# A change to a kernel

A Trainium2 kernel in raw Bass. Each change is traced through the code before it is run; then its result is given, and at the end why.

## The inputs

From the reference program:

~~~python
D_MODEL = 1024
BATCH = 1
SEQ = 2048
DEPTH = 1
DEC_BATCH = 8
DEC_SEQ = 4
PAST_LEN = 2048
PAGE_SIZE = 128
C_CONV = 512
CONV_W = 31
N_HEADS = 8
N_KV_HEADS = 4
HEAD_DIM = 64
Q_PER_KV = N_HEADS // N_KV_HEADS
ATTN_W = N_HEADS * HEAD_DIM
N_IDX_HEADS = 8
IDX_DIM = 64
TOPK_MAX = 256
Q_BLOCK = 128
N_GROUPS = 4
EXP_PER_GROUP = 8
N_EXPERTS = N_GROUPS * EXP_PER_GROUP
EXPERT_TOP_K = 2
D_EXPERT = 256
MOE_BLOCK = 128
DN_ALPHA = (2 * DEPTH) ** 0.25
DN_BETA = (8 * DEPTH) ** -0.25
LN_EPS = 1e-5
SPLIT_SIZES = (C_CONV, C_CONV, N_HEADS * HEAD_DIM, N_KV_HEADS * HEAD_DIM, N_KV_HEADS * HEAD_DIM,
               N_IDX_HEADS * IDX_DIM, IDX_DIM, N_IDX_HEADS, 2 * D_MODEL)
N_IN = sum(SPLIT_SIZES)
SPLIT_POINTS = tuple(np.cumsum(SPLIT_SIZES)[:-1].tolist())
kernel_name = 'hybrid_conformer_dsa_hmoe_step'
~~~

The reference program's inputs, by name, type and shape:

~~~text
x_prompt: float32 [1, 2048, 1024]
x_sample: float32 [8, 4, 1024]
cache_k: float32 [1, 160, 128, 4, 64]
cache_v: float32 [1, 160, 128, 4, 64]
cache_kidx: float32 [1, 160, 128, 64]
state_conv: float32 [1, 8, 30, 512]
page_table: int32 [8, 16]
w_in: float32 [1, 1024, 4680]
b_in: float32 [1, 4680]
conv_w: float32 [1, 31, 512]
conv_b: float32 [1, 512]
conv_ln_g: float32 [1, 512]
conv_ln_b: float32 [1, 512]
w_conv_out: float32 [1, 512, 1024]
w_attn_out: float32 [1, 512, 1024]
w_out: float32 [1, 1024, 1024]
ln1_g: float32 [1, 1024]
ln1_b: float32 [1, 1024]
router_group_w: float32 [1, 1024, 4]
router_group_b: float32 [1, 4]
router_expert_w: float32 [1, 1024, 32]
router_expert_b: float32 [1, 32]
w_gate: float32 [1, 32, 1024, 256]
w_up: float32 [1, 32, 1024, 256]
w_down: float32 [1, 32, 256, 1024]
ln2_g: float32 [1, 1024]
ln2_b: float32 [1, 1024]
~~~

## The kernel

This version passes the check below. Parts that the changes do not touch are left out, as marked.

~~~python
from contextlib import ExitStack
import concourse.bass as bass
from concourse import mybir
F32 = mybir.dt.float32
I32 = mybir.dt.int32
ALU = mybir.AluOpType
ACT = mybir.ActivationFunctionType
AX = mybir.AxisListType
P = 128
D = 1024
KD = D // P
T = 2048
DB, DS = 8, 4
S = DB * DS
TT = T + S
# ... lines 16 to 20 left out
NH, NKV, HD = 8, 4, 64
# ... lines 22 to 32 left out
        self.eng, self.sem, self.count = eng, sem, 0
# ... lines 34 to 47 left out
class Phase:
# ... lines 49 to 58 left out
    def sb(self, name, shape, dt=F32):
        return self.ctx.enter_context(self.nc.sbuf_tensor(self.tag + name, shape, dt))
    def ps(self, name, shape, dt=F32):
        return self.ctx.enter_context(self.nc.psum_tensor(self.tag + "ps_" + name, shape, dt))
    def sem(self, name):
        self.sems.append(self.nc.alloc_semaphore(self.tag + name))
        return self.sems[-1]
# ... lines 66 to 111 left out
EARLY_TILES = [2, 3, 4, 5, 6, 7]
# ... lines 113 to 115 left out
EARLY_COL = {t: 3 * g + i for g, tiles in enumerate(EARLY_GROUPS) for i, t in enumerate(tiles)}
# ... lines 117 to 125 left out
    at = 0
    for first, each, points, last in ((EARLY_AT, 2, ((0, 0), (0, 1), (1, 1)), NE_STEPS),
                                      (LATER_AT, 1, ((0, 0), (0, 1), (1, 0), (1, 1), (2, 0), (2, 1)), len(STEPS))):
# ... lines 129 to 166 left out
def front(nc, c, arena, early, edges, kT, kiT, later, wi_tok):
# ... lines 168 to 170 left out
    with Phase(nc, "p_") as ph:
# ... lines 172 to 198 left out
        row, rowf, partf = vs_mem[:, 2 * P - 8:2 * P], vs_mem[:, 2 * P - 16:2 * P - 8], vs_mem[:, 2 * P - 17:2 * P - 16]
# ... lines 200 to 224 left out
        both = ph.ps("kvw", [P, 2, 512])
# ... lines 226 to 228 left out
        x_loaded = [ph.sem(f"x_loaded{j}") for j in range(9)]
        vec_zero, vec_loaded, vec_turned, vec_kept, pages_loaded, part_made, s_chain = (
            ph.sem(n) for n in ("vec_zero", "vec_loaded", "vec_turned", "vec_kept", "pages_loaded", "part_made", "chain"))
        turned, x_hi_done, x_kept, acc_full, acc_kept, w_hi_done, glu_done, conv_done = (
            ph.sem(n) for n in ("turned", "x_hi_done", "x_kept", "acc_full", "acc_kept", "w_hi_done", "glu_done", "conv_done"))
        h_loaded, h_turned, h_kept, u_ready, u_turned, u_kept, keys_loaded = (
# ... lines 235 to 249 left out
        def part(q):
            half, i, n = PARTS[q]
            width = width_of(half)
            mem = uh_mem[:, i * 4 * width:(i + 1) * 4 * width] if half else glu_mem[:, 0:4 * width]
            return half, width, conv[:, :, i * width:(i + 1) * width], mem.rearrange("p (b t) -> p b t", b=CB)
# ... lines 255 to 265 left out
        with ph.block() as block:
            @block.sync
            def _(sp):
                w_in = c.inp["w_in"][0].rearrange("(k p) n -> p k n", p=P)
                def weights(n):
# ... lines 271 to 411 left out
                def turn(half, j):
                    i = 2 * (8 * half + j)
                    n = rows_in(half, j)
                    pe.wait_ge(x_loaded[j], 16 * (half + 1 if j < 8 else 1))
                    if half and j == 0:
                        pe.wait_ge(scaled, 2)
                    for h in range(2):
                        if i + h >= 4:
                            pe.wait_ge(x_kept, i + h - 3)
                        for k in range(4):
                            f = (4 * h + k) * P
                            m = nc.tensor.transpose(turn_bank[(i + h) % 4][:, k * P:k * P + n], xt[0:n, j, f:f + P], c.ident[0:n, 0:n])
                        m.then_inc(turned, 1)
# ... lines 425 to 569 left out
                def turn(half, j):
                    i, n = 2 * (8 * half + j), rows_in(half, j)
                    for h in range(2):
                        act.wait_ge(turned, i + h + 1)
                        if half:
                            act.wait_ge(acc_full, chunks_before(NS - 1) + (1 if j < 4 else 2))
                        nc.scalar.copy(x_hi[:, 4 * h:4 * h + 4, j * P:j * P + n], turn_bank[(i + h) % 4].rearrange("p (k t) -> p k t", k=4)[:, :, 0:n]).then_inc(x_hi_done, 1)
# ... lines 577 to 722 left out
            def _(dve):
                ch = Chain(dve, s_chain)
                def turn(half, j):
                    i, n = 2 * (8 * half + j), rows_in(half, j)
                    for h in range(2):
                        dve.wait_ge(x_hi_done, i + h + 1)
                        at = slice(j * P, j * P + n)
                        nc.vector.tensor_tensor(x_lo[:, 4 * h:4 * h + 4, at], turn_bank[(i + h) % 4].rearrange("p (k t) -> p k t", k=4)[:, :, 0:n],
                                                x_hi[:, 4 * h:4 * h + 4, at].bitcast(F32), ALU.subtract).then_inc(x_kept, 1)
                def tables():
# ... lines 733 to 807 left out
                def early_sum(i):
                    t, m, a, b = STEPS[i]
                    row = row_of(t)[:, a:b]
# ... lines 811 to 825 left out
                    if m == 3 and b == (t + 1) * P:
                        row, lowest, most, col = row_of(t), e_lowest, e_most, EARLY_COL[t]
# ... lines 828 to 947 left out
    def __init__(self, ph, n, rows=P):
        self.low, self.width, self.mid, self.count, self.step, self.high, self.top, self.need = (
            ph.sb(f"th_{x}", [rows, n]) for x in ("low", "width", "mid", "count", "step", "high", "top", "need"))
# ... lines 951 to 966 left out
    ch.link(nc.vector.tensor_scalar(sure, score, high, None, ALU.is_gt, ALU.add, accum_out=need))
# ... lines 968 to 980 left out
PACE = [0, 0, 0, 8, 8, 8, 8, 8, 12, 12, 16, 14, 14, 12, 0, 0]
PLACES = [(), (1,), (1, 3), (0, 1, 3), (0, 1, 2, 3), (0, 1, 2, 3, 4)]
def choice_steps():
    for t, first, each in ((7, 0, 1), (4, 5, 2), (14, 6, 2), (15, 9, 2), (5, 12, 2), (2, 24, 1), (3, 30, 2)):
# ... lines 985 to 1003 left out
def background(g, i):
    t, part = g // 4, g % 4
    first, last = PACE[t] * part // 4, PACE[t] * (part + 1) // 4
# ... lines 1007 to 1009 left out
    at = sum(PACE[:t]) + first + places.index(i)
    return at % PIECES, at // PIECES
def dotted_in(g):
    for q, first in enumerate(DOTS_FROM):
# ... lines 1014 to 1019 left out
        self.scores, self.dots, self.turns, self.halves = {}, {}, {}, {}
        turn, half = 0, 0
# ... lines 1022 to 1083 left out
def attend_prompt(nc, c, early, edges, kT, kiT, later, wi_tok):
    at = Counts()
    with Phase(nc, "q_") as ph:
# ... lines 1087 to 1107 left out
        step = ph.sb("step", [P, 2])
# ... lines 1109 to 1143 left out
        with ph.block() as block:
            @block.sync
            def _(sp):
                def load_qi(j):
                    last = len(cuts(seek_length(j - 2), 512)) - 1
# ... lines 1149 to 1205 left out
                def turn(g, x):
                    t = g // 4
                    pe.wait_ge(exp_done, 2 * g + x + 1)
                    for a, b in cuts(blocks(t), 4):
                        n = at.turns[g, x, a // 4]
                        bank_free(n)
                        for k in range(a, b):
                            m = nc.tensor.transpose(ps_t[n % 3][:, (k - a) * P:(k - a + 1) * P], sm[:, g % 2, x, k * P:(k + 1) * P], c.ident[:])
                        m.then_inc(t_full, 1)
# ... lines 1215 to 1277 left out
            def _(act):
# ... lines 1279 to 1305 left out
                def exp(g, x):
# ... lines 1307 to 1311 left out
                    row = sm[:, g % 2, x, 0:length(t)]
# ... lines 1313 to 1371 left out
            def _(dve):
                ch = Chain(dve, v_chain)
                def sums(j, m, half, heads=(0, 1)):
# ... lines 1375 to 1381 left out
                    row = sc_row(j)[:, a:b]
# ... lines 1383 to 1391 left out
                def bracket(j):
                    n = seek_length(j)
                    row = sc_row(j)[:, 0:n]
# ... lines 1395 to 1460 left out
                def early_choice(t, stage):
                    n, at_t = (t + 1) * P, slice(EARLY_COL[t], EARLY_COL[t] + 1)
                    row = early_row(early, t) if t in EARLY_TILES else later_row(later, t)
# ... lines 1464 to 1483 left out
                for g in range(NSLOT):
                    t, nxt = g // 4, (g + 1) // 4
                    last, here = (dotted_in(g - 1) if g else None), dotted_in(g)
# ... lines 1487 to 1576 left out
    at = [c.late[:, i * D:(i + 1) * D] for i in (0, 1, 2, 3, 4, 6, 7)]
# ... lines 1578 to 1581 left out
    pool.indirect_dma_start(dst, None, k_rows, bass.IndirectOffsetOnAxis(ap=c.row4[:, t, b:b + 1], axis=0)).then_inc(c.k_loaded[u % KR], 16)
class SampleQueries:
    def __init__(self, c):
        at = c.late[:, 5 * D:6 * D]
# ... lines 1586 to 1604 left out
CHUNKS = [(i * 512, 512) for i in range(4)] + [(2048, DS)]
SLOTS = 16
LQ = LS // 4
NG, NE, EPG, F = 4, 32, 8, 256
NL = NG + NE
NTL = NT + 1
CT = 4
HB = P // CT
NHB = (2 * TT - NE) // HB + NE
NBLK = (NHB + CT - 1) // CT
# ... lines 1615 to 1652 left out
        self.wide = ph.sb("wide", [P, 2 * LS])
# ... lines 1654 to 1659 left out
def prepare(nc, c, mem, y_s, room, branch_weights, first):
    with Phase(nc, "n_") as ph:
# ... lines 1662 to 1671 left out
        part = ph.sb("part", [S, 1], I32)
# ... lines 1673 to 1676 left out
        dot_banks = ph.ps("D", [P, 2, 512])
# ... lines 1678 to 1700 left out
        with ph.block() as block:
# ... lines 1702 to 1745 left out
            def _(pe):
                def index_turn(k):
# ... lines 1748 to 1752 left out
                    for i in range(4):
                        at = (4 * m + i) * 2 * HD
                        last = nc.tensor.transpose(pI[k % 2][:, i * P:(i + 1) * P], index_keys_of(2 * g + b // 2)[:, b % 2, at:at + 2 * HD], c.ident[:])
# ... lines 1756 to 1792 left out
                def turn(u):
                    pe.wait_ge(k_loaded[u % KR], 16 * (u // KR + 1))
                    for gh in range(2):
                        e = 2 * u + gh
                        if e >= 5:
                            pe.wait_ge(kept[(e - 5) % 2], (e - 5) // 2 + 1)
                        elif e >= 3:
                            pe.wait_ge(i_kept[e - 3], 8)
                        for s in range(4):
                            k = s * 2 * P + gh * P
                            m = nc.tensor.transpose(ptk[e % 5][:, s * P:(s + 1) * P], kk[u % KR][:, k:k + P], c.ident[:])
                        m.then_inc(turned, 1)
# ... lines 1805 to 1892 left out
            def _(dve):
# ... lines 1894 to 1917 left out
                def weights():
# ... lines 1919 to 1986 left out
def mix(nc, c, mem, y_s, room, wc, wa, branch_weights, first, logits, pk):
    NB = T // 512
    items = [ORDER[4 * b:4 * b + 4] if b < LAST_BLOCK else ORDER[4 * b:] for b in range(NB)]
    with Phase(nc, "x2_") as ph:
# ... lines 1991 to 2008 left out
        x1 = c.late[:, 6 * D:8 * D].rearrange("p (i d) -> p i d", i=2)
# ... lines 2010 to 2026 left out
        top, negmax, total, part = ph.sb("top", [P, 2, len(CHUNKS)]), ph.sb("negmax", [P, 2]), ph.sb("total", [P, 2]), ph.sb("part", [P, NKV])
# ... lines 2028 to 2030 left out
        pX, pS = ph.ps("X", [P, 512]), ph.ps("S", [P, 512])
        o_weights, affine, made, x_loaded = (ph.sem(n) for n in ("o_weights", "affine", "made", "x_loaded"))
        x1_stored = [ph.sem(f"x1_stored{i}") for i in range(2)]
        ab_full, m_done, c_full, c_kept, var_ready, rstd_ready, x1_ready, x_full, x_kept, r_full, r_kept, s_chain = (
# ... lines 2035 to 2059 left out
        with ph.block() as block:
            @block.sync
            def _(sp):
# ... lines 2063 to 2066 left out
                def gate(b, f):
# ... lines 2068 to 2193 left out
            def _(pe):
# ... lines 2195 to 2317 left out
                def turn(n, h):
                    r = rows_of(ORDER[n])
                    if h == 0:
                        pe.wait_ge(x1_ready, n + 1)
                        if n:
                            pe.wait_ge(r_kept, n)
                        if n == 8:
                            pe.wait_ge(mask_used, 7)
                    else:
                        pe.wait_ge(x_kept, 2 * n + (1 if turned_into(n, 1) is pX else 0))
                    for k in range(4):
                        m = nc.tensor.transpose(turned_into(n, h)[:, k * P:k * P + r], x1[0:r, n % 2, (4 * h + k) * P:(4 * h + k + 1) * P], c.ident[0:r, 0:r])
                    m.then_inc(x_full, 1)
                def route(n):
                    r = rows_of(ORDER[n])
                    if n == 0:
                        pe.wait_ge(first.r_weights, 32)
                    pe.wait_ge(x_kept, 2 * n + 2)
                    for k in range(KD):
                        m = nc.tensor.matmul(pX[0:r, 0:NL], x1T[:, k, 0:r], wr[:, k, :], start=(k == 0), stop=(k == KD - 1))
                    m.then_inc(r_full, 1)
# ... lines 2339 to 2373 left out
            def _(act):
                def sample(pos):
# ... lines 2376 to 2383 left out
                    if step_of(TURN_AT, (5, 5), pos):
# ... lines 2385 to 2390 left out
                        else:
                            nc.scalar.copy(pT[:, 4 * t:4 * t + 4, :], pS[:].rearrange("p (s r) -> p s r", s=4)).then_inc(p_kept, 1)
                    if step_of(OT_AT, (1, 1), pos):
                        g = step_of(OT_AT, (1, 1), pos)[0]
                        act.wait_ge(so_turned, 2 * g + 2)
                        for x in range(2):
                            half = slice(x * HD, (x + 1) * HD)
                            src = pS[half, 0:P].rearrange("d (b k x q) -> d x k b q", b=4, k=CB, x=2)[:, x]
                            nc.scalar.copy(oT_s[half, :, 16 * g:16 * g + 16].rearrange("d k (b q) -> d k b q", b=4), src).then_inc(so_kept, 1)
                    if pos == GATES_AT:
                        act.wait_ge(gs_turned, 4)
                        nc.scalar.copy(gates_s, pB[0]).then_inc(gs_kept, 1)
                def round_weights(k):
                    if k == 0:
                        act.wait_ge(first.wo_loaded, 16)
                    nc.scalar.copy(wo_hi[:, k], wo_raw[:, k]).then_inc(wo_hi_done, 1)
                def round_up(b, f):
                    act.wait_ge(m_done, 8 * b + f + 1)
                    nc.scalar.copy(mT_hi[:, f], raw[:, f % 2]).then_inc(m_hi_done, 1)
                def keep(n, h):
# ... lines 2411 to 2414 left out
                    nc.scalar.copy(x1T[:, 4 * h:4 * h + 4, 0:r], turned_into(n, h).rearrange("p (k t) -> p k t", k=4)[:, :, 0:r]).then_inc(x_kept, 1)
# ... lines 2416 to 2438 left out
            def _(dve):
# ... lines 2440 to 2442 left out
                def end_search():
# ... lines 2444 to 2446 left out
                    dve.sem_inc(edges_ready, 1)
                def tally():
# ... lines 2449 to 2453 left out
                    dve.sem_inc(tallied, 1)
                def choose():
# ... lines 2456 to 2460 left out
                    dve.sem_inc(parts_masked, 1)
                def mask_chunk(g, i):
# ... lines 2463 to 2468 left out
                    dve.sem_inc(mask_used, 1)
                    if i == 4:
                        nc.vector.tensor_scalar(negmax[:, g:g + 1], top[:, g, i:i + 1], -SM_SCALE, None, ALU.mult).then_inc(max_ready, 1)
                def normalise(g):
# ... lines 2473 to 2481 left out
                    dve.sem_inc(so_ready, 1)
                def sample(pos):
                    for r in rounds_at(pos):
                        dve.wait_ge(counted, r + 1)
                        search_round(ch, nc.vector, th, [(0, 1, SIGNS_LEFT, ALU.is_le)])
                        dve.sem_inc(mid_ready, 1)
# ... lines 2488 to 2509 left out
                def logit(n):
# ... lines 2511 to 2513 left out
                    nc.vector.tensor_tensor(logits[0:r, t, :], pX[0:r, 0:NL], rb[0:r], ALU.add).then_inc(r_kept, 1)
                n = 0
                for b in range(NB):
# ... lines 2517 to 2540 left out
                    for m, t in enumerate(items[b]):
# ... lines 2542 to 2550 left out
                        dve.wait_ge(x_loaded, 16 * (n + 1))
# ... lines 2552 to 2556 left out
                        dve.sem_inc(c_kept, 1)
# ... lines 2558 to 2576 left out
                        dve.sem_inc(x1_ready, 1)
# ... lines 2578 to 2599 left out
def pick(ch, nc, logits, pk, wk, a, b, stage):
# ... lines 2601 to 2603 left out
    if stage == 0:
# ... lines 2605 to 2608 left out
        for g in range(NG):
            part = slice(g * EPG, (g + 1) * EPG)
            ch.mark(nc.vector.tensor_tensor(el[:, :, part], le[:, :, part], goh[:, :, g:g + 1].to_broadcast([P, n, EPG]), ALU.add))
        ch.sync()
    else:
        x = stage - 1
        ch.link(nc.vector.tensor_reduce(pk.tops[:, x, a:b], el, AX.X, ALU.max))
        first_of(ch, nc, pk.oh[:, x, a:b], el, pk.tops[:, x, a:b], pk.order[:], t1, (P, n, NE))
        if x == 0:
            ch.link(nc.vector.scalar_tensor_tensor(el, pk.oh[:, 0, a:b], -BIG, el, ALU.mult, ALU.add))
MIDDLE = T // 2
WS, WD, LAG, FIRST = 4, 5, 3, 2
YS, YA, YEARLY = 8, 8, 6
# ... lines 2622 to 2627 stand in the diff
        self.d = ph.sb("wd", [P, WD, 2, D])
        self.gu_loaded = [ph.sem(f"gu_loaded{a}") for a in range(WS)]
        self.d_loaded = [ph.sem(f"d_loaded{a}") for a in range(WD)]
        self.rows = ph.sb("rows", [P, 2, D])
        self.x_loaded = [ph.sem(f"x_loaded{i}") for i in range(2)]
        self.y_filled = ph.sem("y_filled")
        self.y_stored = [ph.sem(f"y_stored{i}") for i in range(2)]
# ... lines 2635 to 2637 left out
    return w.gu[:, t % YS // 2, t % 2].rearrange("p k f -> p (k f)").rearrange("p (a d) -> p a d", a=2)
def gather_pair(pool, c, w, place, t):
# ... lines 2640 to 2647 stand in the diff
def load_gate_up(q, c, w, e, slot):
    for g, name in enumerate(("w_gate", "w_up")):
        src = c.inp[name][0].rearrange("e (p k) f -> p e (k f)", k=KD)
        q.dma_start(w.gu[:, bass.ds(slot, 1), g].rearrange("p a k f -> p a (k f)"), src[:, bass.ds(e, 1)]).then_inc(w.gu_loaded[slot], 16)
# ... lines 2652 to 2659 stand in the diff
        both = ph.sb("both", [P, NTL, NE], BF16)
        gsum = ph.sb("gsum", [P, NTL, 1])
        ratio, ratio1 = ph.sb("ratio", [P, NTL, 1]), ph.sb("ratio1", [P, NTL, 1])
        ones, below = ph.sb("ones", [P, P], BF16), ph.sb("below", [P, P], BF16)
        spare = c.shared[:, 3 * NTL * NE:]
        square = spare[:, 0:P]
        cnt_i = ph.sb("cnt_i", [P, NE], I32)
        cnt, nblk, end, start = (spare[:, 4 * P + i * NE:4 * P + (i + 1) * NE] for i in range(4))
        rank = c.shared[:, 2 * NTL * NE:3 * NTL * NE].rearrange("p (t e) -> p t e", t=NTL)
        el = c.shared[:, 0:2 * NTL * NE].rearrange("p (a t e) -> p a t e", a=2, t=NTL)
# ... lines 2670 to 2673 left out
        cut = ph.sb("cut", [P, 2, 2, NTL], I32)
        cutf = spare[:, 3 * P:3 * P + 4 * NTL].rearrange("p (a x t o) -> p a x t o", a=2, x=2, o=1)
        count = spare[:, P:2 * P].rearrange("p (o n) -> p o n", o=1)
# ... lines 2677 to 2687 stand in the diff
            def _(sp):
                for e in range(FIRST):
                    load_gate_up(sp, c, w, e, e)
            @block.gpsimd
            def _(pool):
# ... lines 2693 to 2696 left out
                nc.gpsimd.iota(token[:], [[P, NTL], [0, 1]], base=-MIDDLE, channel_multiplier=1, allow_small_or_imprecise_dtypes=True).then_inc(made, 1)
                pool.wait_ge(made, 5)
# ... lines 2699 to 2707 stand in the diff
                    load_down(act, c, w, e, e)
                act.wait_ge(e_ready, 1)
                nc.scalar.activation(pk.ex[:], pk.ex[:], ACT.Exp).then_inc(e_done, 1)
                nc.scalar.activation(ratio[:], ratio[:], ACT.Exp).then_inc(e_done, 1)
            @block.tensor
            def _(pe):
# ... lines 2714 to 2721 left out
                for t in range(NT - 1):
                    m = nc.tensor.matmul(first_rank[:, (t + 1) * NE:NT * NE].rearrange("p (t e) -> p t e", e=NE), ones[:],
                                         both[:, t:t + 1, :].to_broadcast([P, NT - 1 - t, NE]), start=False, stop=(t == NT - 2))
                m.then_inc(rank_full, 1)
                pe.wait_ge(exc_ready, 1)
                for x in range(2):
                    nc.tensor.matmul(pe_row[0:1, x * ROWB:(x + 1) * ROWB], exc[:, x:x + 1], c.ident[0:ROWB, 0:ROWB], start=True, stop=True).then_inc(row_full, 1)
                for a in range(2):
                    for h, (t0, t1) in enumerate(parts):
                        pe.wait_ge(places_ready, 2 * a + h + 1)
                        for t in range(t0, t1):
# ... lines 2733 to 2738 stand in the diff
                for stage in range(3):
                    pick(ch, nc, logits, pk, wk, NT - 1, NT, stage)
                ch.link(nc.vector.tensor_tensor(both[:], pk.oh[:, 0], pk.oh[:, 1], ALU.add))
                ch.mark(nc.vector.memset(both[S:2 * S, NT, :], 0.0))
                ch.link(nc.vector.memset(both[2 * S:P, NT, :], 0.0))
                dve.sem_inc(m_ready, 1)
                ch.link(nc.vector.tensor_tensor(ratio[:], pk.tops[:, 1], pk.tops[:, 0], ALU.subtract))
                dve.sem_inc(e_ready, 1)
# ... lines 2747 to 2759 left out
                nc.vector.tensor_scalar(exc[:], exc[:], float(NE - 1), None, ALU.min).then_inc(exc_ready, 1)
# ... lines 2761 to 2780 left out
                for a in range(2):
                    for t0, t1 in parts:
# ... lines 2783 to 2786 left out
                        ch.link(nc.vector.tensor_tensor(col[:, t0:t1], cutf[:, a, 1, t0:t1].to_broadcast([P, n, COLS]), count[:, :, 0:COLS].to_broadcast([P, n, COLS]), ALU.is_equal))
                        ch.link(nc.vector.tensor_tensor(col[:, t0:t1], col[:, t0:t1], token[:, t0:t1].to_broadcast([P, n, COLS]), ALU.mult))
                        dve.sem_inc(places_ready, 1)
                dve.wait_ge(e_done, 2)
                ch.link(nc.vector.tensor_reduce(gsum[:], pk.ex[:], AX.X, ALU.add))
                ch.link(nc.vector.tensor_scalar(ratio1[:], ratio[:], 1.0, None, ALU.add))
                ch.link(nc.vector.tensor_tensor(gsum[:], gsum[:], ratio1[:], ALU.mult))
# ... lines 2794 to 2820 stand in the diff
        def tile_of(x):
            return slice(x * HB, (x + 1) * HB)
        def part(k):
            return slice(k * P, (k + 1) * P)
        with ph.block() as block:
            @block.sync
            def _(sp):
                def groups_of(e):
                    return sp.value_load(groups_before[0:1, e:e + 1], min_val=1, max_val=NBLK)
                def next_down(e):
                    sp.wait_ge(y_full, groups_of(e) * 2 * CT + 2 * CT)
# ... lines 2832 to 2836 left out
                for j in range(SURE, NBLK):
                    sp.dma_start(c.yb[j * P:j * P + P, :], c.x1[0:P, :]).then_inc(w.y_filled, 16)
                for e in range(NE - WS):
                    sp.wait_ge(gu_full, groups_of(e) * CT + CT)
# ... lines 2841 to 2844 left out
                    next_down(e)
                for q in range(LAG):
# ... lines 2847 to 2853 stand in the diff
                for t in range(2 * LAG, NEXT):
                    load_residual(sp, c, last, t)
# ... lines 2856 to 2863 stand in the diff
                pool.wait_ge(w.y_stored[1], live // 2 * 16 + 16)
                pool.sem_inc(seen_pool, 1)
                for t in range(YEARLY):
                    if t % 2 == 0:
                        pool.wait_ge(gu_full, done[t // 2] * CT + CT)
                        pool.sem_inc(seen_pool, 1)
                    gather_pair(pool, c, w, place, t)
            @block.tensor
# ... lines 2872 to 2886 stand in the diff
                        if k == 0:
                            pe.wait_ge(gu_landed, j + 1)
                        for x in range(CT):
                            if x and k % 2 == 0:
                                pe.wait_ge(gu_kept[x], CH * j + (k // 2 + 1))
                            weights = gu_of[x][:, :, k, :] if x else w.gu[:, bass.ds(e % WS, 1), :, k, :].rearrange("p a g f -> p (a g) f")
                            m = nc.tensor.matmul(pG[slot][tile_of(x), :].rearrange("p (g f) -> p g f", g=2), xT[:, k, tile_of(x)], weights,
                                                 start=(k == 0), stop=(k == KD - 1))
                            if k == KD - 1:
                                m.then_inc(gu_full, 1)
                def turn_hidden(j, k):
                    pe.wait_ge(h_done, 2 * j + (k + 5))
                    pe.wait_ge(h_kept, 2 * j + (k + 1))
                    nc.tensor.transpose(pH[k][:, 0:P], hh[:, part(k)], c.ident[:]).then_inc(h_turned, 1)
                def down(j, e):
                    pe.wait_ge(d_landed, j + 1)
                    for x in range(1, CT):
                        pe.wait_ge(d_kept[x], j + 1)
# ... lines 2905 to 2955 stand in the diff
                def copy_gate_up(e):
                    x = CT - 1
                    for slot in range(WS):
                        act.wait_ge(w.gu_loaded[slot], (e + (WS - slot)) // WS * 32 + 32)
                    act.sem_inc(gu_landed, 1)
                    for q in range(CH):
                        nc.scalar.copy(gu_of[x][:, :, 2 * q:2 * q + 2, :].rearrange("p g k f -> p g (k f)"),
                                       w.gu[:, bass.ds(e % WS, 1), :, 2 * q:2 * q + 2, :].rearrange("p a g k f -> p (a g) (k f)")).then_inc(gu_kept[x], 1)
                def copy_down(e):
# ... lines 2965 to 2967 left out
                    act.sem_inc(d_landed, 1)
                    nc.scalar.copy(d_of[x].rearrange("p k d -> p (k d)"), w.d[:, bass.ds(e % WD, 1)].rearrange("p a k d -> p (a k d)")).then_inc(d_kept[x], 1)
                def silu(b, j):
                    act.wait_ge(gu_full, CT * j + 2 * CT)
                    act.wait_ge(h_done, 2 * j + 4)
                    nc.scalar.activation(sg[:], pG[b][:, 0:F], ACT.Silu).then_inc(sg_done, 1)
# ... lines 2974 to 2983 stand in the diff
                    if more:
# ... lines 2985 to 3001 stand in the diff
                    step(2 * i + 1, 1, i)
                    step(2 * i + 2, 0, i)
                act.wait_ge(w.y_filled, 16 * (NBLK - SURE))
                with act.Fori(SURE // 2, rounds) as i:
                    step(2 * i + 1, 1, i)
                    step(2 * i + 2, 0, i)
                for s in range(2 * rounds + 1, NBLK):
                    step(s, s % 2, (s - 1) // 2, s + 1 < NBLK)
                keep_y((NBLK - 1) // 2, (NBLK - 1) % 2, NBLK - 1)
                store((NBLK - 1) % 2, NBLK - 1)
            @block.vector
# ... lines 3013 to 3019 stand in the diff
                    dve.wait_ge(sg_done, j + 1)
                    dve.wait_ge(h_kept, 2 * j + (k + 1))
                    at = part(k)
                    nc.vector.tensor_tensor(hh[:, at], sg[:, at], pG[b][:, F + k * P:F + (k + 1) * P], ALU.mult).then_inc(h_done, 1)
# ... lines 3024 to 3030 stand in the diff
                        for x in range(1, CT - 1):
                            nc.vector.tensor_copy(gu_of[x][:, :, 2 * q:2 * q + 2, :].rearrange("p g k f -> p g (k f)"),
                                                  w.gu[:, bass.ds(e[x] % WS, 1), :, 2 * q:2 * q + 2, :].rearrange("p a g k f -> p (a g) (k f)")).then_inc(gu_kept[x], 1)
                def copy_down(j, e):
# ... lines 3035 to 3073 stand in the diff
    rows = [min(P, TT - t * P) for t in range(NTL)]
    H = D // 2
    with Phase(nc, "o_") as ph:
# ... lines 3077 to 3079 left out
        pZ = [ph.ps(f"Z{i}", [P, 2, H]) for i in range(ZS)]
# ... lines 3081 to 3086 left out
        with ph.block() as block:
            @block.sync
            def _(sp):
# ... lines 3090 to 3096 left out
                for b in range(2):
                    sp.wait_ge(w.y_stored[b], STORES[b])
# ... lines 3099 to 3111 left out
            def _(act):
                def diagonal(t):
# ... lines 3114 to 3116 left out
                    for a in range(2):
                        nc.scalar.activation(diag[0:n, t % ZS, a, :], c.ident[0:n, :], ACT.Identity, scale=gate[0:n, a, t:t + 1]).then_inc(diag_made, 1)
# ... lines 3119 to 3155 left out
            def _(dve):
                def sum_up(t):
                    n = rows[t]
                    dve.wait_ge(last.loaded[t], 16)
# ... lines 3160 to 3191 left out
def build(nc, inp, out, upto=99, skip=()):
# ... lines 3193 to 3198 left out
    c.x1 = nc.dram_tensor("x1", (TT, D), F32).ap()
# ... lines 3200 to 3203 left out
    with Phase(nc, "g_") as g:
        c.shared = g.sb("shared", [P, CB * HALF])
        c.early = g.sb("early", [P, P * sum(t + 1 for t in EARLY_TILES)])
        c.late = g.sb("late", [P, 8 * D])
        c.kid_loaded = [g.sem(f"kid_loaded{i}") for i in range(DB // 2)]
        c.k_loaded = [g.sem(f"k_loaded{i}") for i in range(KR)]
        c.y_stored, c.wa_loaded, c.sq_loaded, c.sw_loaded, c.new_loaded = (g.sem(n) for n in ("y_stored", "wa_loaded", "sq_loaded", "sw_loaded", "new_loaded"))
        c.q_loaded, c.qi_loaded, c.oT_stored = ([g.sem(f"{n}{i}") for i in range(2)] for n in ("q_loaded", "qi_loaded", "oT_stored"))
        c.ident = g.sb("ident", [P, P])
# ... lines 3213 to 3224 left out
        with Phase(nc, "b_") as ph:
            logits = ph.sb("logits", [P, NTL, NL])
            gate = ph.sb("gate", [P, 2, NTL])
            place = ph.sb("place", [P, 2, NTL], I32)
            pk = Picks(ph)
            with Phase(nc, "y_") as ph2:
# ... lines 3231 to 3239 left out
                if upto >= 7:
                    mix(nc, c, mem, y_s, room, wc, wa, branch_weights, first, logits, pk)
# ... lines 3242 to 3256 stand in the diff
    import numpy as _np
    import concourse.bacc as _bacc
# ... lines 3259 to 3270 left out
~~~

## The check

Each version is built for the chip and then run in the instruction-level simulator with its race detector on. The run must end, and the outputs must be finite and agree with the reference within bounds. A version can fail by a data race, a semaphore race, a deadlock, NaN or inf, wrong values, a read of memory that it has not written, or a refusal by the build. The simulator fills memory that was never written with NaN and refuses most reads of bytes that still belong to an earlier tile. The race detector takes semaphore waits and drains, with what follows from them, as order. Queue order serves between TensorE's matmuls and transposes, except in the row-tile case below; on another engine it does not order a compute instruction's write after an earlier compute instruction's read, whatever the distance. It also counts as data races, when nothing orders them, two engines on one PSUM bank and 32-partition quadrant, reads included; two matmuls from different row tiles of one tiling mode into one bank and quadrant; and two Pool instructions in which different Q7 cores both read or both write the same 16 partitions, the cores being counted from each operand's start partition. A wait on an engine's compute instruction covers its earlier compute instructions. Most reads of SBUF or PSUM bytes last written under another tensor's name are refused, padding included.

## Change 1, to the kernel above

~~~diff
--- before.py
+++ after.py
@@ -2622,6 +2622,7 @@
 NEXT = 11
 LATE = NE - LAG - 2
 SURE = -(-2 * TT // P)
+QD = D // CT
 class Weights:
     def __init__(self, ph):
         self.gu = ph.sb("wgu", [P, WS, 2, KD, F])
@@ -2640,8 +2641,13 @@
     n = min(P, TT - t * P)
     for a in range(2):
         pool.indirect_dma_start(pair_of(w, t)[0:n, a, :], None, c.yb, bass.IndirectOffsetOnAxis(ap=place[0:n, a, t:t + 1], axis=0)).then_inc(w.ye_loaded[t % YS], 16)
-def gather_rows(pool, c, w, slot_tok, j):
-    pool.indirect_dma_start(w.rows[:, j % 2, :], None, c.x1, bass.IndirectOffsetOnAxis(ap=slot_tok[:, j:j + 1], axis=0)).then_inc(w.x_loaded[j % 2], 16)
+def gather_first_rows(pool, c, w, first_tok):
+    pool.indirect_dma_start(w.rows[:, 0, :], None, c.x1, bass.IndirectOffsetOnAxis(ap=first_tok[:, 0:1], axis=0)).then_inc(w.x_loaded[0], 16)
+def gather_quarters(pool, c, w, slot_quarter, j):
+    quarters = c.x1.rearrange("t (r d) -> (t r) d", r=CT)
+    for x in range(CT):
+        pool.indirect_dma_start(w.rows[:, j % 2, x * QD:(x + 1) * QD], None, quarters,
+                                bass.IndirectOffsetOnAxis(ap=slot_quarter[:, x, j:j + 1], axis=0)).then_inc(w.x_loaded[j % 2], 16)
 def load_residual(q, c, last, t):
     n = min(P, TT - t * P)
     q.dma_start(last.z[t][0:n, :], c.x1[t * P:t * P + n, :]).then_inc(last.loaded[t], 16)
@@ -2652,8 +2658,9 @@
 def load_down(q, c, w, e, slot):
     src = c.inp["w_down"][0].rearrange("e (k p) d -> p e k d", k=2)
     q.dma_start(w.d[:, bass.ds(slot, 1)], src[:, bass.ds(e, 1)]).then_inc(w.d_loaded[slot], 16)
-def route(nc, c, logits, pk, gate, place, slot_tok, tables, last, w):
+def route(nc, c, logits, pk, gate, place, slots, tables, last, w):
     expert_of, groups_before = tables
+    first_tok, slot_quarter = slots
     BF16 = mybir.dt.bfloat16
     with Phase(nc, "r_") as ph:
         wk = PickWork(ph, 1)
@@ -2677,11 +2684,14 @@
         token = ph.sb("token", [P, NTL, 1])
         row = ph.sb("row_of", [P, 2, NTL, P], F32R)
         col = ph.sb("col_of", [P, NTL, COLS], F32R)
+        pick_tile = c.late[:, 0:CT * P].rearrange("p (x r s) -> p x r s", x=CT, r=CT)
+        slotf, quarter_of = c.late[:, CT * P:CT * P + NBLK], c.late[:, CT * P + NBLK:CT * P + NBLK + 1]
         all_sum, last_sum, first_rank, last_rank = (ph.ps(n, [P, 512]) for n in ("all_sum", "last_sum", "first_rank", "last_rank"))
-        pe_row, pslot = ph.ps("row", [P, 512]), ph.ps("slot", [P, 512])
+        pe_row, pslot, pquarter = ph.ps("row", [P, 512]), ph.ps("slot", [P, 512]), ph.ps("quarter", [P, 512])
         made, below_made, e_ready, e_done, m_ready, sums_full, rank_full, exc_ready, row_full, places_ready, col_used, slots_full, slots_known, s_chain = (
             ph.sem(n) for n in ("made", "below_made", "e_ready", "e_done", "m_ready", "sums_full", "rank_full", "exc_ready", "row_full",
                                 "places_ready", "col_used", "slots_full", "slots_known", "chain"))
+        tiles_made, slots_kept, quarters_full, quarters_known = (ph.sem(n) for n in ("tiles_made", "slots_kept", "quarters_full", "quarters_known"))
         parts = ((0, NTL // 2), (NTL // 2, NTL))
         with ph.block() as block:
             @block.sync
@@ -2699,9 +2709,16 @@
                 nc.gpsimd.affine_select(out=square, in_=square, compare_op=ALU.is_gt, fill=0.0, base=0, pattern=[[1, P]], channel_multiplier=-1).then_inc(below_made, 1)
                 pool.wait_ge(below_made, 1)
                 nc.gpsimd.tensor_copy(below[:], square).then_inc(below_made, 1)
+                for x in range(CT):
+                    one = c.ident[:, x * HB:(x + 1) * HB].rearrange("p (r s) -> p r s", r=1)
+                    nc.gpsimd.tensor_copy(pick_tile[:, x], one.to_broadcast([P, CT, HB])).then_inc(tiles_made, 1)
+                    pool.wait_ge(tiles_made, 2 * x + 1)
+                    nc.gpsimd.memset(quarter_of[x * HB:(x + 1) * HB], float(CT * MIDDLE + x)).then_inc(tiles_made, 1)
+                    pool.wait_ge(tiles_made, 2 * x + 2)
                 pool.wait_ge(slots_known, 1)
-                for j in range(2):
-                    gather_rows(pool, c, w, slot_tok, j)
+                gather_first_rows(pool, c, w, first_tok)
+                pool.wait_ge(quarters_known, 1)
+                gather_quarters(pool, c, w, slot_quarter, 1)
             @block.scalar
             def _(act):
                 for e in range(FIRST):
@@ -2733,6 +2750,11 @@
                             n = min(P, TT - t * P)
                             m = nc.tensor.matmul(pslot[:, 0:COLS], row[0:n, a, t, :], col[0:n, t, :], start=(a == 0 and t == 0), stop=(a == 1 and t == NTL - 1))
                         m.then_inc(slots_full if a and h else col_used, 1)
+                pe.wait_ge(tiles_made, 2 * CT)
+                pe.wait_ge(slots_kept, 1)
+                for x in range(CT):
+                    m = nc.tensor.matmul(pquarter[:, x * NBLK:(x + 1) * NBLK], pick_tile[:, x].rearrange("p r s -> p (r s)"), slotf, start=True, stop=True)
+                m.then_inc(quarters_full, 1)
             @block.vector
             def _(dve):
                 ch = Chain(dve, s_chain)
@@ -2794,27 +2816,32 @@
                 ch.link(nc.vector.reciprocal(gate[:, 0], gsum[:, :, 0]))
                 ch.link(nc.vector.tensor_tensor(gate[:, 1], gate[:, 0], ratio[:, :, 0], ALU.mult))
                 dve.wait_ge(slots_full, 1)
-                nc.vector.tensor_scalar(slot_tok[:], pslot[:, 0:NBLK], float(MIDDLE), None, ALU.add).then_inc(slots_known, 1)
-def experts(nc, c, slot_tok, tables, place, last, w):
+                nc.vector.tensor_scalar(first_tok[:], pslot[:, 0:1], float(MIDDLE), None, ALU.add).then_inc(slots_known, 1)
+                nc.vector.tensor_copy(slotf, pslot[:, 0:NBLK]).then_inc(slots_kept, 1)
+                dve.wait_ge(tiles_made, 2 * CT)
+                dve.wait_ge(quarters_full, 1)
+                nc.vector.tensor_scalar(slot_quarter[:].rearrange("p x j -> p (x j)"), pquarter[:, 0:CT * NBLK], float(CT), quarter_of,
+                                        ALU.mult, ALU.add).then_inc(quarters_known, 1)
+def experts(nc, c, slot_quarter, tables, place, last, w):
     expert_of, groups_before = tables
     with Phase(nc, "e_") as ph:
         xg = w.rows
         xT = ph.sb("xT", [P, KD, P])
         sg = ph.sb("sg", [P, F])
         hh = ph.sb("hh", [P, F])
-        hT = ph.sb("hT", [P, 2, P])
         y = ph.sb("y", [P, 2, D])
         d_own = ph.sb("d_own", [P, 2, D])
         wide = 2 * KD * F
+        hT = [c.shared[:, wide:wide + P], c.early[:, 4 * D:4 * D + P]]
         gu_of = [None] + [m.rearrange("p (g k f) -> p g k f", g=2, k=KD) for m in (c.shared[:, 0:wide], c.late[:, 0:wide], c.late[:, wide:2 * wide])]
         d_of = [None] + [c.early[:, i * 2 * D:(i + 1) * 2 * D].rearrange("p (k d) -> p k d", k=2) for i in range(2)] + [d_own]
         pX = [ph.ps(f"X{i}", [P, 512]) for i in range(2)]
         pG = [ph.ps(f"G{i}", [P, 512]) for i in range(2)]
         pH = [ph.ps(f"H{k}", [P, 512]) for k in range(2)]
-        pY = [ph.ps(f"Y{i}", [P, 512]) for i in range(2)]
+        pY = ph.ps("Y", [P, 2, 512])
         x_turned, x_kept, gu_full, sg_done, h_done, h_turned, h_kept, y_full, seen, seen_pool, gu_landed, d_landed = (
             ph.sem(n) for n in ("x_turned", "x_kept", "gu_full", "sg_done", "h_done", "h_turned", "h_kept", "y_full", "seen", "seen_pool", "gu_landed", "d_landed"))
-        y_kept = [ph.sem(f"y_kept{i}") for i in range(2)]
+        y_kept = ph.sem("y_kept")
         gu_kept, d_kept = ([None] + [ph.sem(f"{n}{x}") for x in range(1, CT)] for n in ("gu_kept", "d_kept"))
         CH = KD // 2
         rounds = (NBLK - 3) // 2
@@ -2847,7 +2874,7 @@
                     sp.wait_ge(y_full, groups_of(LATE + q) * 2 * CT + 2 * CT)
                     for t in range(2 * q, 2 * q + 2):
                         load_residual(sp, c, last, t)
-                sp.wait_ge(x_turned, 2 * NBLK)
+                sp.wait_ge(x_kept, NBLK + 1)
                 sp.dma_start(w.rows[:, 0, :], c.inp["ln2_g"].to_broadcast([P, D])).then_inc(w.affine_loaded, 16)
                 sp.dma_start(w.rows[:, 1, :], c.inp["ln2_b"].to_broadcast([P, D])).then_inc(w.affine_loaded, 16)
                 sp.wait_ge(gu_full, CT * NBLK + CT)
@@ -2856,8 +2883,8 @@
             @block.gpsimd
             def _(pool):
                 for j in range(2, NBLK):
-                    pool.wait_ge(x_turned, 2 * j - 2)
-                    gather_rows(pool, c, w, slot_tok, j)
+                    pool.wait_ge(x_kept, j)
+                    gather_quarters(pool, c, w, slot_quarter, j)
                 live = pool.value_load(groups_before[0:1, NE - 1:NE], min_val=1, max_val=NBLK)
                 done = [pool.value_load(groups_before[0:1, NE - WS + slot:NE - WS + slot + 1], min_val=1, max_val=NBLK) for slot in range(WS - 1)]
                 pool.wait_ge(w.y_stored[0], (live + 1) // 2 * 16 + 16)
@@ -2872,15 +2899,14 @@
             def _(pe):
                 pe.sem_inc(gu_full, CT)
                 pe.sem_inc(y_full, 2 * CT)
-                def turn(slot, turns, j, h, first=False):
-                    pe.wait_ge(w.x_loaded[slot], 16 * turns + 16)
-                    if not first:
-                        pe.wait_ge(x_kept, 2 * j - 2 + (h + 1))
-                    for k in range(4):
-                        m = nc.tensor.transpose(pX[h][:, part(k)], xg[:, slot, 4 * h + k:D:KD], c.ident[:])
-                    m.then_inc(x_turned, 1)
+                def turn_first():
+                    pe.wait_ge(w.x_loaded[0], 16)
+                    for h in range(2):
+                        for k in range(4):
+                            m = nc.tensor.transpose(pX[h][:, part(k)], xg[:, 0, 4 * h + k:D:KD], c.ident[:])
+                        m.then_inc(x_turned, 1)
                 def up(slot, j, e):
-                    pe.wait_ge(x_kept, 2 * j + 2)
+                    pe.wait_ge(x_kept, j + 2)
                     pe.wait_ge(h_done, 2 * j + 2)
                     pe.sem_inc(seen, 1)
                     for k in range(KD):
@@ -2905,51 +2931,45 @@
                     for k in range(2):
                         pe.wait_ge(h_kept, 2 * j + (k + 3))
                         for h in range(2):
-                            if k == 0:
-                                pe.wait_ge(y_kept[h], j + 1)
+                            if k == 0 and h == 0:
+                                pe.wait_ge(y_kept, j + 1)
                             pe.sem_inc(seen, 1)
                             for x in range(CT):
                                 cols = slice(h * 512, (h + 1) * 512)
                                 weights = d_of[x][:, k, cols] if x else w.d[:, bass.ds(e % WD, 1), k, cols].rearrange("p a f -> p (a f)")
-                                m = nc.tensor.matmul(pY[h][tile_of(x), :], hT[:, k, tile_of(x)], weights, start=(k == 0), stop=(k == 1))
+                                m = nc.tensor.matmul(pY[tile_of(x), h, :], hT[k][:, tile_of(x)], weights, start=(k == 0), stop=(k == 1))
                                 if k == 1:
                                     m.then_inc(y_full, 1)
                 def first_of_group(j):
                     return pe.value_load(expert_of[0:1, bass.ds(CT * j, 1)], min_val=0, max_val=NE - 1)
-                def step(s, b, turns):
+                def step(s, b):
                     e, earlier = first_of_group(s), first_of_group(s - 1)
-                    up(b, s, e)
                     for k in range(2):
                         turn_hidden(s - 1, k)
-                    if turns is not None:
-                        for h in range(2):
-                            turn(1 - b, turns, s + 1, h)
+                    up(b, s, e)
                     down(s - 1, earlier)
-                for h in range(2):
-                    turn(0, 0, 0, h, first=True)
+                turn_first()
                 up(0, 0, first_of_group(0))
-                for h in range(2):
-                    turn(1, 0, 1, h)
                 with pe.Fori(0, rounds) as i:
-                    step(2 * i + 1, 1, i + 1)
-                    step(2 * i + 2, 0, i + 1)
+                    step(2 * i + 1, 1)
+                    step(2 * i + 2, 0)
                 for s in range(2 * rounds + 1, NBLK):
-                    step(s, s % 2, (s + 1) // 2 if s + 1 < NBLK else None)
+                    step(s, s % 2)
                 for k in range(2):
                     turn_hidden(NBLK - 1, k)
                 down(NBLK - 1, first_of_group(NBLK - 1))
             @block.scalar
             def _(act):
-                act.sem_inc(y_kept[1], 1)
+                act.sem_inc(y_kept, 1)
                 for b in range(2):
                     act.sem_inc(w.y_stored[b], 16)
                 for slot in range(WS):
                     act.sem_inc(w.gu_loaded[slot], 32)
                 for slot in range(WD):
                     act.sem_inc(w.d_loaded[slot], 16)
-                def keep_x(j):
+                def keep_first():
                     for h in range(2):
-                        act.wait_ge(x_turned, 2 * j + (h + 1))
+                        act.wait_ge(x_turned, h + 1)
                         nc.scalar.copy(xT[:, 4 * h:4 * h + 4, :], pX[h][:].rearrange("p (k t) -> p k t", k=4)).then_inc(x_kept, 1)
                 def last_of(j):
                     return act.value_load(expert_of[0:1, bass.ds(CT * j + CT - 1, 1)], min_val=0, max_val=NE - 1)
@@ -2974,10 +2994,9 @@
                 def keep_y(i, b, j):
                     act.wait_ge(w.y_stored[b], 16 * i + 16)
                     act.wait_ge(y_full, 2 * CT * j + 4 * CT)
-                    nc.scalar.copy(y[:, b, 512:D], pY[1][:]).then_inc(y_kept[1], 1)
+                    nc.scalar.copy(y[:, b, :], pY[:].rearrange("p h d -> p (h d)")).then_inc(y_kept, 1)
                 def store(b, j):
-                    act.wait_ge(y_kept[0], j + 2)
-                    act.wait_ge(y_kept[1], j + 2)
+                    act.wait_ge(y_kept, j + 2)
                     act.dma_start(c.yb[bass.ds(j * P, P), :], y[:, b, :]).then_inc(w.y_stored[b], 16)
                 def step(s, b, i, more=True):
                     e = last_of(s)
@@ -2985,17 +3004,15 @@
                         after = last_of(s + 1)
                     silu(b, s)
                     if more:
-                        keep_x(s + 1)
                         copy_gate_up(after)
                     keep_y(i, 1 - b, s - 1)
                     copy_down(e)
                     store(1 - b, s - 1)
                 nc.scalar.activation(sg[:, 0:1], c.ident[:, 0:1], ACT.Silu)
                 e, after = last_of(0), last_of(1)
-                keep_x(0)
+                keep_first()
                 copy_gate_up(e)
                 silu(0, 0)
-                keep_x(1)
                 copy_gate_up(after)
                 copy_down(e)
                 with act.Fori(0, SURE // 2) as i:
@@ -3013,7 +3030,6 @@
             def _(dve):
                 dve.sem_inc(h_done, 4)
                 dve.sem_inc(h_kept, 2)
-                dve.sem_inc(y_kept[0], 1)
                 def middle_of(j):
                     return [None] + [dve.value_load(expert_of[0:1, bass.ds(CT * j + x, 1)], min_val=0, max_val=NE - 1) for x in range(1, CT - 1)]
                 def gated(b, j, k):
@@ -3024,7 +3040,7 @@
                 def keep_hidden(j, k):
                     dve.wait_ge(h_turned, 2 * j + (k + 1))
                     dve.wait_ge(y_full, 2 * CT * j + 2 * CT)
-                    nc.vector.tensor_copy(hT[:, k, :], pH[k][:, 0:P]).then_inc(h_kept, 1)
+                    nc.vector.tensor_copy(hT[k], pH[k][:, 0:P]).then_inc(h_kept, 1)
                 def copy_gate_up(j, e):
                     dve.wait_ge(gu_landed, j + 1)
                     for q in range(CH):
@@ -3035,39 +3051,39 @@
                     dve.wait_ge(d_landed, j + 1)
                     for x in range(1, CT - 1):
                         nc.vector.tensor_copy(d_of[x].rearrange("p k d -> p (k d)"), w.d[:, bass.ds(e[x] % WD, 1)].rearrange("p a k d -> p (a k d)")).then_inc(d_kept[x], 1)
-                def keep_y(i, b, j):
-                    dve.wait_ge(y_full, 2 * CT * j + 3 * CT)
-                    dve.wait_ge(w.y_stored[b], 16 * i + 16)
-                    nc.vector.tensor_copy(y[:, b, 0:512], pY[0][:]).then_inc(y_kept[0], 1)
-                def step(s, b, i, more=True):
+                def turn(slot, landed, j):
+                    dve.wait_ge(gu_full, CT * j + CT)
+                    dve.wait_ge(w.x_loaded[slot], landed)
+                    nc.vector.transpose(xT[:].rearrange("p k (x s) -> p k x s", x=CT),
+                                        xg[:, slot, :].rearrange("p (x f k) -> p k x f", x=CT, k=KD)).then_inc(x_kept, 1)
+                def step(s, b, landed, more=True):
                     e = middle_of(s)
                     if more:
                         after = middle_of(s + 1)
                     for k in range(2):
                         keep_hidden(s - 1, k)
+                    if more:
+                        turn(1 - b, landed, s + 1)
                     for k in range(2):
                         gated(b, s, k)
                     if more:
-                        dve.wait_ge(gu_full, CT * s + 2 * CT)
                         copy_gate_up(s + 1, after)
-                    keep_y(i, 1 - b, s - 1)
                     dve.wait_ge(y_full, 2 * CT * s + 2 * CT)
                     copy_down(s, e)
                 e, after = middle_of(0), middle_of(1)
                 copy_gate_up(0, e)
+                turn(1, 16 * CT, 1)
                 for k in range(2):
                     gated(0, 0, k)
-                dve.wait_ge(gu_full, 2 * CT)
                 copy_gate_up(1, after)
                 copy_down(0, e)
                 with dve.Fori(0, rounds) as i:
-                    step(2 * i + 1, 1, i)
-                    step(2 * i + 2, 0, i)
+                    step(2 * i + 1, 1, 16 * CT * i + (16 + 16 * CT))
+                    step(2 * i + 2, 0, 16 * CT * i + 2 * 16 * CT)
                 for s in range(2 * rounds + 1, NBLK):
-                    step(s, s % 2, (s - 1) // 2, s + 1 < NBLK)
+                    step(s, s % 2, 16 * CT * ((s + 1) // 2) + (16 if s % 2 else 16 * CT), s + 1 < NBLK)
                 for k in range(2):
                     keep_hidden(NBLK - 1, k)
-                keep_y((NBLK - 1) // 2, (NBLK - 1) % 2, NBLK - 1)
 ZS = 3
 STORES = [16 * ((NBLK + 1 - b) // 2) + 16 for b in range(2)]
 def combine(nc, c, gate, place, last, w):
@@ -3242,15 +3258,15 @@
             with Phase(nc, "l_") as ph3:
                 last = Ctx()
                 tables = [ph3.sb(n, [1, k], I32) for n, k in (("expert_of", CT * NBLK), ("groups_before", NE))]
-                slot_tok = ph3.sb("slot_tok", [P, NBLK], I32)
+                slots = first_tok, slot_quarter = ph3.sb("first_tok", [P, 1], I32), ph3.sb("slot_quarter", [P, CT, NBLK], I32)
                 last.loaded = [ph3.sem(f"loaded{t}") for t in range(NTL)]
                 w = Weights(ph3)
                 last.z = ([w.d[:, (LATE + i // 2) % WD, i % 2] for i in range(2 * LAG)] + [c.late[:, i * D:(i + 1) * D] for i in range(8)]
                           + [c.shared[:, i * D:(i + 1) * D] for i in range(2)] + [w.d[:, (LATE + LAG) % WD, 0]])
                 if upto >= 8:
-                    route(nc, c, logits, pk, gate, place, slot_tok, tables, last, w)
+                    route(nc, c, logits, pk, gate, place, slots, tables, last, w)
                 if upto >= 9:
-                    experts(nc, c, slot_tok, tables, place, last, w)
+                    experts(nc, c, slot_quarter, tables, place, last, w)
                 if upto >= 10:
                     combine(nc, c, gate, place, last, w)
 def kernel(**inputs):
~~~

### Trace

1. The hunks in order.
   - `QD = D // CT` = 256 is added.
   - `gather_rows` is replaced by `gather_first_rows` and `gather_quarters` (four indirect DMAs per block on `w.x_loaded[j % 2]`).
   - `route` takes `first_tok` and `slot_quarter`. It adds `pick_tile`, `slotf` and `quarter_of` in `c.late`, PSUM bank `pquarter`, and semaphores `tiles_made`, `slots_kept`, `quarters_full`, `quarters_known`.
   - Pool, PE and DVE of `route` gain the code that makes quarter indices.
   - `experts` moves `hT` into `c.shared` and `c.early`, merges `pY` into one tensor, and makes `y_kept` single.
   - SP and Pool wait on new `x_kept` values. PE turns only block 0 and runs `turn_hidden` before `up`.
   - ACT loses `keep_x` and copies all of `pY`. DVE gains `turn` and loses `keep_y`.
   - `build` allocates the new index tiles.

2. Constants. TT = 2080, so NHB = 4128 // 32 + 32 = 161, NBLK = 41, SURE = 33, rounds = 19. The loop covers s = 1..38 and the tail covers 39 and 40.

3. Does the new layout give the old xT? The old one was xT[p, k, t] = x[t, 8p + k]. The Trainium skill's VectorE page says a DVE transpose works on independent 32×32 blocks. Input column (x, f, k) in partition 32q+s therefore lands at xT[32q+f, k, 32x+s]. The wanted value is token 32x+s at element (32q+f)·8+k = 256q+8f+k. So rows[32q+s, 256x..] must hold quarter q of token 32x+s, and the index must be 4·tok[32x+s] + q.

4. Does `slot_quarter` hold that? `pick_tile[:, x]` is `c.ident[:, 32x:32x+32]` repeated four times. The matmul yields out[32r+s, j] = slotf[32x+s, j], which is token − 1024. Times 4 plus `quarter_of` = 4096 + q gives 4·tok + q. The largest is 4·2079 + 3 = 8319, the last row of the 8320-row `quarters` view. Small integers through F32 identities stay exact. Output column x·41 + j matches the "p x j" view. Values agree.

5. New operands in `route`. `pquarter` receives 164 fp32 columns, 656 bytes, inside one bank. Could each `start=True` harm the others? By the skill's PSUM page it clears bits rather than data, and no group here accumulates across instructions. The DVE `tensor_scalar` has one PSUM tensor, an immediate and one [P,1] pointer, writing int32 to SBUF: legal. Pool touches only SBUF. Seven printed banks are in use, one more than before, while `experts` takes eight in the same outer scope.

6. Is the Pool code racy between Q7 cores? The full copy writes every partition from its own core. The memset at x = 1 starts at partition 32, so the checker counts cores 0 and 1 there. `pool.wait_ge(tiles_made, 2 * x + 1)` separates it from the copy before, and `2 * x + 2` from the copy after. At x = 3 the waits are 7 and 8. Each increment is waited before the next, so no count is ambiguous. PE and DVE wait for 8. That question closes.

7. Who writes what is read? `slotf` is written by DVE and PE waits `slots_kept`. `quarter_of` is written in all four quadrants before DVE reads it. `first_tok` and `slot_quarter` are each waited by Pool before their DMA. All `c.late` accesses go under its one name. `gu_of` overwrites these bytes only in the next phase, after the PE read that `quarters_known` implies.

8. `hT` space. `c.early` is 128·(3+…+8) = 128·33 = 4224 columns, and 4D + P = 4224: an exact fit above `d_of`'s 4096. `c.shared` is CB·HALF, and HALF's line is left out. The slice ends at 4224 = 4·1056, and 1056 is the row count of a second half with the 32 samples, as nine `x_loaded` tiles imply. If HALF were 1024 the slice would overrun; the printed lines do not settle it, though the split between two hosts suits 4224. Net SBUF growth in `route` is about 500 bytes; the total cannot be formed.

9. `x_kept` counts. ACT gives 2 for block 0. DVE gives one for each j = 1..40, ending at 42 = NBLK + 1, which SP awaits. `up(j)` waits j+2: 2, 3, …, 42. Can ACT and DVE increments mix? `turn(1)` waits gu_full ≥ 8, reached only by `up(0)`, which waited for x_kept ≥ 2. They are ordered.

10. `rows` reuse. Gather j waits x_kept ≥ j. For j = 2, block 0 has been copied out after both `x_turned`. For j = 3, `turn(1)` is done. For j = 40, `turn(38)` is done. The two slots behave alike.

11. `x_loaded` targets. Slot 1: block 1 gives 64, block 3 gives 128; `step(2)` at i = 0 waits 128. Slot 0: 16, then 80 for block 2; `step(1)` waits 80. At i = 18, `step(37)` waits 64·18+80 = 1232 = 16+64·19 for block 38. At s = 39 the wait is 64·20+16 = 1296 for block 40. s = 40 does not turn. Could a later gather fill the count? Gather j+2 needs `turn(j)` done, so only full sums pass.

12. Write after read on xT and `gu_of`. `turn(j)` waits gu_full ≥ 4j+4, all of `up(j-1)`. The removed `gu_full ≥ CT*s + 2*CT` before `copy_gate_up(s+1)` is the same number as `turn(s+1)`'s 4s+8, earlier on the DVE queue. ACT's copy follows `silu(s)`'s wait of 4s+8.

13. Deadlock at step s. PE `turn_hidden(s-1)` needs `gated(s-1)`, from DVE step s-1, and `keep_hidden(s-2)`. `up(s)` needs `turn(s)` and `copy_gate_up(s)`, both from DVE step s-1. Then DVE `keep_hidden(s-1)` needs only `turn_hidden` and down(s-2). `turn(s+1)` needs `up(s)`. PE `down(s-1)` needs `keep_hidden(s-1)`, `copy_down(s-1)` and y_kept ≥ s, that is `keep_y(s-2)` in ACT step s-1. DVE's final y_full wait of 8s+8 is down(s-1). For s = 1 the preset counts stand in for missing predecessors; for s = 40 no turn is required. No cycle.

14. `pY`. It starts with y_kept = 1. `down(j)` waits j+1 before its first write and so protects both banks. `keep_y(j)` waits y_full ≥ 8j+16, all eight k = 1 matmuls of `down(j)` included. The advanced page allows one instruction to read several PSUM banks. The store waits j+2 on ACT's own copy. DVE no longer touches these banks, so the only engine pair there is PE and ACT, which the waits above order.

15. Operands of the transpose: both are [128, 8, 4, 32] fp32 in SBUF with three free dimensions. The skill describes the blocks, but does not say whether the builder takes a stepped 4-byte pattern. This stays a residual risk.

16. Weighing: counts, order and index algebra all close. The riskiest access is `gather_quarters` overwriting `w.rows` while DVE may read it, closed by `pool.wait_ge(x_kept, j)`. Remaining doubts are HALF and the transpose operand. The forecast is a pass.

Verdict before the run: it passes the check (chance of passing: 80 in 100).

### Result

The version passed the check. It also gave the right result on a Trainium2 chip.

## Why change 1 passed

A near version failed with a data race:

~~~text
RaceCondition: Serialization hazard (Pool instruction with Q7 core 2 writing SBUF partitions 32-47 then Pool instruction with Q7 core 0 writing SBUF partitions 32-47): the earlier instruction is Pool instruction #813 and engine Pool is only synchronized with Pool instructions through #809 when the current instruction issues; two Q7 cores both reading, or both writing, the same 16 SBUF partitions at the same time can corrupt data and hang the Pool engine (seen on trn2 hardware). Make the Pool engine wait for the earlier instruction's completion before it issues the current one.
Earlier instruction:
[cut]
~~~

From that version to this one:

~~~diff
--- before.py
+++ after.py
@@ -2713,5 +2713,7 @@
                     one = c.ident[:, x * HB:(x + 1) * HB].rearrange("p (r s) -> p r s", r=1)
                     nc.gpsimd.tensor_copy(pick_tile[:, x], one.to_broadcast([P, CT, HB])).then_inc(tiles_made, 1)
+                    pool.wait_ge(tiles_made, 2 * x + 1)
                     nc.gpsimd.memset(quarter_of[x * HB:(x + 1) * HB], float(CT * MIDDLE + x)).then_inc(tiles_made, 1)
+                    pool.wait_ge(tiles_made, 2 * x + 2)
                 pool.wait_ge(slots_known, 1)
                 gather_first_rows(pool, c, w, first_tok)
~~~

The easiest place to break is the new Pool loop in `route`. `nc.gpsimd.tensor_copy(pick_tile[:, x], ...)` starts at partition 0, so Q7 core 2 writes partitions 32-47. At x = 1, `nc.gpsimd.memset(quarter_of[x * HB:(x + 1) * HB], ...)` starts at partition 32, so core 0 writes those same partitions, although the bytes differ.

The rule comes from the message: two Q7 cores must not both write the same 16 partitions at once. The Trainium skill's GPSIMD page adds that consecutive Pool instructions are no barrier between the cores.

`pool.wait_ge(tiles_made, 2 * x + 1)` completes the copy before the memset: 3 at x = 1. `pool.wait_ge(tiles_made, 2 * x + 2)` completes the memset before the next copy: 4 before the copy of x = 2.

The near version lacks exactly these two lines. Its message has core 2 and then core 0 writing 32-47, with Pool synchronised only through #809 while the earlier instruction is #813. The pair is likely the copy and memset at x = 1. The reverse order, a memset followed by the next copy, is what the second wait covers; a version lacking only that wait was not run.

The trace in hindsight. The forecast was right. Step 6 decided it: the memset at partition 32 is counted from core 0, and the waits, 7 and 8 at x = 3, separate it from both neighbouring copies. Recounted: NBLK = 41, the largest quarter index 8319, `x_kept` ending at 42, and `x_loaded` targets 1232 and 1296 all hold.

Step 8 rested on the left-out HALF line and guessed 1056; the pass settles that the slice of `c.shared` fits. Step 15 left open whether the stepped fp32 `nc.vector.transpose` is accepted; the build, the simulator and the chip run settle that it is, with right results.

To carry over. When Pool instructions with different start partitions are added side by side, count the Q7 cores from each operand's start and check for a completion wait in both directions wherever different cores write the same 16 partitions, even if the bytes are disjoint.
